# A change to a kernel

A Trainium2 kernel in Tile. Each change is traced through the code before it is run; then its result is given, and at the end why.

## The inputs

From the reference program:

~~~python
D_MODEL = 1024
BATCH = 1
SEQ = 512
DEPTH = 1
DEC_BATCH = 8
DEC_SEQ = 8
PAST_LEN = 4096
PAGE_SIZE = 128
M_HEADS = 4
M_HEAD_DIM = 128
M_WIDTH = M_HEADS * M_HEAD_DIM
M_CONV = 4
M_CHUNK = 64
R_HEADS = 8
R_HEAD_DIM = 64
R_WIDTH = R_HEADS * R_HEAD_DIM
R_DECAY_LORA = 64
R_A_LORA = 64
R_GATE_LORA = 128
R_COLS = 3 * R_WIDTH + R_DECAY_LORA + R_A_LORA + R_GATE_LORA
D_FF = 2816
F_CONV = 3
PLE_DIM = 256
EPS = 1e-6
GN_EPS = 64e-5
M_QK = 0
M_V = 2 * M_WIDTH
M_O = 3 * M_WIDTH
M_I = 4 * M_WIDTH
M_F = M_I + M_HEADS
M_END = M_F + M_HEADS
R_START = M_END
R_END = R_START + R_COLS
G_START = R_END
N_IN = G_START + 2 * D_MODEL
RC_R = 0
RC_K = R_WIDTH
RC_V = 2 * R_WIDTH
RC_W = 3 * R_WIDTH
RC_A = RC_W + R_DECAY_LORA
RC_G = RC_A + R_A_LORA
kernel_name = "mlstm_rwkv7_gated_hybrid_step"
_first_inputs = setup_inputs
_narrow_inputs = setup_inputs
~~~

## The kernel

This version passes the check below. Parts that the changes do not touch are left out, as marked.

~~~python
import math
import numpy as np
import concourse.bass as bass
from concourse import mybir
F32 = mybir.dt.float32
F32R = mybir.dt.float32r
AF = mybir.ActivationFunctionType
ALU = mybir.AluOpType
AX = mybir.AxisListType
PSUM = bass.MemoryType.PSUM
DRAM = bass.MemoryType.DRAM
P = 128
D = 1024
TP = 512
NB = 8
TS = 8
T = TP + NB * TS
HF = T // 2
KD = D // P
NFF = 22
RT = 14
EPS = 1e-6
# ... lines 23 to 29 stand in the diff
                  ("m_conv_w", 32), ("m_conv_b", 8), ("m_norm_g", 4), ("r_mix", 14),
                  ("r_w0", 4), ("r_a0", 4), ("r_kk", 4), ("r_ka", 4), ("r_rk", 4),
                  ("r_ln_g", 4), ("r_ln_b", 4), ("f_conv_w", 66), ("f_conv_b", 22),
                  ("i_bias", 1), ("f_bias", 1)):
    VEC[_name] = _n
    _n += _w
NV = _n
# ... lines 37 to 43 stand in the diff
def constants():
    c = np.zeros((P, NC_), np.float32)
    def put(name, a):
# ... lines 47 to 52 stand in the diff
    strict = (j[:, None] < j[None, :]).astype(np.float32)
    incl = (j[:, None] <= j[None, :]).astype(np.float32)
    same = (j[:, None] // 8 == j[None, :] // 8).astype(np.float32)
    ra = np.concatenate([incl, strict], 1)
    ar = np.concatenate([strict, incl], 1)
    put("mk0", np.concatenate([ra, ra], 0))
    put("mk1", np.concatenate([ar, ar], 0))
    ras = np.concatenate([incl * same, strict * same], 1)
# ... lines 61 to 74 stand in the diff
    st0 = ExitStack()
    def pool(stack, name, bufs=1, space=None, **kw):
# ... lines 77 to 79 left out
    with st0:
        cp = pool(st0, "const")
# ... lines 82 to 88 stand in the diff
        cst = cp.tile([P, NC_], F32, name="cst")
        def vcol(name, k=0, rows=P):
            return vec[0:rows, VEC[name] + k:VEC[name] + k + 1]
        def cc(name, w=P, rows=P, off=0):
            a = CST[name] + off
            return cst[0:rows, a:a + w]
        ident = cc("ident")
        ones = cc("ones")
        def wload(src, nk, m=P, pl=None, tags=("wh", "wl"), bufs=3):
            pl = pl or wp
            wr = wp.tile([P, 4, P], F32, tag="wr", name="wr", bufs=4)
            wh = pl.tile([P, 4, P], F32R, tag=tags[0], name="wh", bufs=bufs)
            wl = pl.tile([P, 4, P], F32R, tag=tags[1], name="wl", bufs=bufs)
            SY.dma_start(wr[:, 0:nk, 0:m], src)
# ... lines 103 to 115 stand in the diff
            if ws is None:
                ws = wpieces(src, n, m)
            if halves:
# ... lines 119 to 133 stand in the diff
        def split(pl, tag, src, bufs=1, scale=None):
            xh = pl.tile([P, T], F32R, tag=tag + "h", name=tag + "h", bufs=bufs)
            xl = pl.tile([P, T], F32R, tag=tag + "l", name=tag + "l", bufs=bufs)
            S.copy(xh, src)
            V.tensor_tensor(xl, src, xh, ALU.subtract)
            return xh, xl
# ... lines 140 to 145 left out
        def to_rows(pl, cols, g, tag, pt="m"):
            bc = pl.tile([P, 5, P], F32, tag=tag, name="bc")
# ... lines 148 to 154 left out
        def rms_half(pl, acc, hf, pt="m"):
# ... lines 156 to 179 left out
        def norm_half(pl, xt, acc, hf, gname, out, pt="m"):
# ... lines 181 to 197 left out
        stX = ExitStack()
# ... lines 199 to 203 left out
        d_y = [dr.tile([P, T], F32, name=f"d_y{m}") for m in range(8)]
# ... lines 205 to 220 left out
        mp = pool(stM, "mlstm", side="right", reuse_waits="tile")
        rp = pool(stR, "rwkv", reuse_waits="tile")
        def zeroed(pl, shape, name, val=0.0, dt=F32):
            t = pl.tile(shape, dt, name=name)
            G.memset(t, val)
            return t
# ... lines 227 to 230 left out
        m0 = mp.tile([4, NB], F32, name="m0")
# ... lines 232 to 235 left out
        omix = dv[:, 0:14]
        V.tensor_scalar(omix, vec[:, VEC["r_mix"]:VEC["r_mix"] + 14], -1.0, 1.0, ALU.mult, ALU.add)
# ... lines 238 to 249 left out
        def r_tile(j, tag, bufs=1):
            pss = dense(I["w_in"][j], xs1, halves=j == 12)
            zr = rp.tile([P, 585], F32, tag="zr", name="zr", bufs=2)
            G.memset(zr[:, 0:1], 0.0)
            zs = smp(zr, 1)
            G.tensor_copy(zs[:, :, 0], sts[:, j, :])
# ... lines 256 to 268 stand in the diff
        xgd = r_tile(13, "xgd")
        S.activation(xgd, xgd, AF.Tanh, scale=0.5)
        V.tensor_scalar(xgd, xgd, 0.5, 0.5, ALU.mult, ALU.add)
# ... lines 272 to 275 left out
        NPP = 1
        scr = [[dr.tile([18, 4160], F32, name=f"scr{i}{a}") for a in "qt"] for i in range(2)]
        zt = rp.tile([P, 585], F32, tag="zr", name="zscr", bufs=2)
        G.memset(zt, 0.0)
        for a in scr:
# ... lines 281 to 303 stand in the diff
                c = slice(hf * HF, (hf + 1) * HF)
                pw, pa = bank("r"), bank("r")
                TE.matmul(pw[:, 0:HF], lw[0:64, :], xwa[0:64, c], start=True, stop=True)
                TE.matmul(pa[:, 0:HF], lw[64:128, :], xwa[64:128, c], start=True, stop=True)
                S.activation(sp[:, c], pw[:, 0:HF], AF.Tanh, bias=hw0[:, p:p + 1], scale=0.5)
                S.activation(tha[:, c], pa[:, 0:HF], AF.Tanh, bias=ha0[:, p:p + 1], scale=0.5)
# ... lines 310 to 316 stand in the diff
            S.activation(Wp[:, :, 1:65], cs[:, 0:TP].rearrange("p (c x) -> p c x", c=8), AF.Exp, scale=sc)
            S.activation(Ws[:, :, 1:9], cs[:, TP:T].rearrange("p (c x) -> p c x", c=8), AF.Exp, scale=sc)
            winv = rp.tile([P, T], F32, tag="t4", name="winv")
            S.activation(winv, cs, AF.Exp, scale=-sc)
            sq = rp.tile([P, T], F32, tag="t2", name="sq")
# ... lines 322 to 326 left out
            for w, c, m in token_blocks():
                TE.matmul(pm[0:m, 2 * w:2 * w + 2], sq[:, c], cc("bones")[:, 0:128:64], start=True, stop=True)
            V.tensor_scalar(kc[:, 0:4, :], pm[:, 0:8].rearrange("p (w g) -> p w g", g=2), 1e-24, None, ALU.max)
# ... lines 330 to 340 stand in the diff
                return W[:, 0:520].rearrange("p (i s x) -> p i s x", i=4, s=2)[:, :, :, o:o + 64], Ws[:, :, o:o + 8]
            def put(t, inner, a, b, bs=None):
                d, ds = slots(t, inner)
                V.tensor_tensor(d, pr(a), b if bs is not None else pr(b), ALU.mult)
                if bs is None:
                    V.tensor_tensor(ds, a[:, TP:T], b[:, TP:T], ALU.mult)
                else:
                    V.tensor_tensor(ds.rearrange("p (b x) -> p b x", b=NB), a[:, TP:T].rearrange("p (b x) -> p b x", b=NB), bs, ALU.mult)
# ... lines 349 to 352 left out
            na = rp.tile([P, T], F32, tag="t2", name="na")
            V.tensor_scalar(na, tha, -0.5, -0.5, ALU.mult, ALU.add)
            V.tensor_tensor(na, na, winv, ALU.mult)
            put(BK, 1, nkk, na)
            k2 = rp.tile([P, T], F32, tag="t1", name="k2")
# ... lines 358 to 371 stand in the diff
                TE.matmul(out, BK[r, c * P:(c + 1) * P], AR[r, c * P:(c + 1) * P], start=True, stop=True)
            for par in range(2):
                pms = [bank("r"), bank("r")]
# ... lines 375 to 377 left out
                Gd = (G0, G1)[par]
                mk = cc(f"mk{par}").unsqueeze(1).to_broadcast([P, 4, P])
                for h in range(2):
                    V.tensor_tensor(Gd[:, h, 0:4, :], pms[h].rearrange("p (i x) -> p i x", i=4), mk, ALU.mult)
            pms = [bank("r"), bank("r")]
# ... lines 383 to 466 stand in the diff
            pmv = pm.rearrange("p (w x) -> p w x", w=4)
            S.copy(UV[0:64, 0:8:2, :], pmv[0:64])
# ... lines 469 to 595 stand in the diff
                S.activation(xf[:, c], pss[hf][32:36, 0:HF], AF.Identity, bias=vcol("f_bias", 0, 4))
            S.activation(t1, xf, AF.Abs)
            S.activation(t1, t1, AF.Exp, scale=-1.0)
# ... lines 599 to 627 left out
            s0 = mp.tile([4, NB], F32, name="s0")
# ... lines 629 to 631 left out
            V.tensor_tensor(s0x, cc("s0sel", 32, 4).rearrange("p (h b) -> p h b", h=4),
                            s0.unsqueeze(1).to_broadcast([4, 4, NB]), ALU.mult)
# ... lines 634 to 642 left out
            S.copy(colt[0:64, 4], pm[0:64, 0:P].rearrange("p (g x) -> p g x", g=4)[:, :, 0:4])
            for r, n0, n1 in ((slice(0, P), 0, 4), (slice(0, 64), 4, 5)):
                V.tensor_scalar(colt[r, n0:n1, 1, :], colt[r, n0:n1, 1, :], 0.5, None, ALU.mult)
# ... lines 646 to 652 stand in the diff
            evac_pad(z, pss, 3)
            G.tensor_copy(o_mconv[:, j, 0:3], z[:, TP:TP + 3])
            G.tensor_copy(o_mconv[:, j, 3:27].rearrange("p (b x) -> p b x", b=NB), zs[:, :, TS:TS + 3])
            y = mp.tile([P, 600], F32, tag="zy", name="zy", bufs=1)
            def w(i):
                return vcol("m_conv_w", 8 * i + j)
# ... lines 659 to 665 stand in the diff
            def sv(t):
                return t[:, TP:600].rearrange("p (b x) -> p b x", b=NB)[:, :, 3:11]
# ... lines 668 to 672 left out
        def mlstm_head(h):
            q = qk_tile(h, "q")
            k = qk_tile(4 + h, "k")
            pss = dense(I["w_in"][RT + 8 + h], xs1)
            v = mp.tile([P, T], F32, tag="zy", name="v", bufs=1)
# ... lines 678 to 690 left out
            og = mp.tile([P, T], F32, tag="og", name="og", bufs=1)
# ... lines 692 to 711 left out
            V.tensor_tensor(Es, pM[0:64, 0:64], cc("msmp", 64, 64), ALU.add)
# ... lines 713 to 715 left out
            QM = mp.tile([P, NB * 72], F32, tag="hn", name="QM")
# ... lines 717 to 733 left out
            hn = mp.tile([P, 5, P], F32, tag="hn", name="hn")
# ... lines 735 to 790 left out
        def gate(i):
            pss = dense(I["w_in"][RT + 16 + 8 * (i % 2) + i // 2], xs1)
            th = mp.tile([P, T], F32, tag="gst", name="gst", bufs=2)
            for hf in range(2):
                S.activation(th[:, hf * HF:(hf + 1) * HF], pss[hf][:, 0:HF], AF.Tanh, scale=0.5)
# ... lines 796 to 805 stand in the diff
            SY.dma_start(y, d_y[k])
            return split(pl, f"y{k % 4}", y)
        def gated(m, ab, xs, out):
            pss = dense(I["w_br"][m, :, 4 * ab:4 * ab + 4, :], xs)
            th = gp.tile([P, T], F32, tag="th", name="th", bufs=3)
# ... lines 811 to 825 left out
        for m in range(8):
# ... lines 827 to 829 left out
            xh = bp.tile([P, T], F32R, name=f"mgh{m}")
            xl = bp.tile([P, T], F32R, name=f"mgl{m}")
            S.activation(xh, yb, AF.Copy, scale=0.5)
# ... lines 833 to 839 stand in the diff
        for m in range(8):
# ... lines 841 to 867 left out
        for hf in range(2):
# ... lines 869 to 910 left out
        for hf in range(2):
# ... lines 912 to 921 left out
        for hf in range(2):
# ... lines 923 to 941 left out
def pack(i):
# ... lines 943 to 968 left out
    for n, c in VEC.items():
        if n in ("i_bias", "f_bias"):
            vec[0:4, c] = a["m_" + n][0]
        else:
            t = a[n].reshape(-1, P).T
# ... lines 974 to 979 stand in the diff
    o["st_m"] = np.ascontiguousarray(a["state_mlstm_m"][0].T)
# ... lines 981 to 983 left out
    S = a["state_rwkv_S"][0].reshape(NB, 4, 2, 64, 64)
# ... lines 985 to 1007 left out
def kernel(**inputs):
# ... lines 1009 to 1011 left out
    arrays = pack(inputs)
# ... lines 1013 to 1019 stand in the diff
~~~

## The check

Each version is built for the chip and then run in the instruction-level simulator with its race detector on. The run must end, and the outputs must be finite and agree with the reference within bounds. A version can fail by a data race, a semaphore race, a deadlock, NaN or inf, wrong values, a read of memory that it has not written, or a refusal by the build. The simulator fills memory that was never written with NaN and refuses most reads of bytes that still belong to an earlier tile. Tile gives a tile its slot at its first write; tiles of one tag take their slots in the order in which the code first writes them, while other ready work may be reordered; a deadlock over slots is found when the kernel is built.

## Change 1, to the kernel above

~~~diff
--- before.py
+++ after.py
@@ -23,7 +23,7 @@
 GN_EPS = 64e-5
 KSC = 128.0 ** -0.5
 DEC = math.exp(-0.5)
-PLAN = "r0 m0 g0 g1 r1 m1 g2 g3 r2 m2 g4 g5 r3 m3 g6 g7 g8 g9 g10 g11 g12 g13 g14 g15".split()
+PLAN = "x0 a0 b0 x1 a1 s0 c0 m0 b1 g0 g1 x2 a2 s1 c1 m1 b2 g2 g3 x3 a3 s2 c2 m2 b3 g4 g5 s3 c3 m3 g6 g7 g8 g9 g10 g11 g12 g13 g14 g15".split()
 VEC = {}
 _n = 0
 for _name, _w in (("norm1_g", 8), ("norm2_g", 8), ("ple_norm_g", 8), ("final_norm_g", 8),
@@ -37,7 +37,7 @@
 CST = {}
 _n = 0
 for _name, _w in (("ident", 128), ("ones", 128), ("bones", 128), ("mk0", 128), ("mk1", 128),
-                  ("mk2", 128), ("bmask", 8), ("msmp", 64), ("sel", 512), ("s0sel", 32)):
+                  ("mk2", 128), ("bmask", 8), ("msmp", 64), ("s0sel", 32), ("ident2", 64)):
     CST[_name] = _n
     _n += _w
 NC_ = _n
@@ -47,6 +47,7 @@
         c[:a.shape[0], CST[name]:CST[name] + a.shape[1]] = a
     put("ident", np.eye(P))
     put("ones", np.ones((P, P)))
+    put("ident2", np.concatenate([np.eye(64), np.eye(64)], 0))
     i = np.arange(P)
     put("bones", (i[:, None] // 64 == i[None, :] // 64).astype(np.float32))
     j = np.arange(64)
@@ -61,14 +62,16 @@
     put("mk2", np.concatenate([ras, ras], 0))
     put("bmask", ((i[:, None] % 64) // 8 == np.arange(8)[None, :]).astype(np.float32))
     put("msmp", (1.0 - incl * same) * np.float32(1e30))
-    sel = np.zeros((36, 4, P), np.float32)
     s0s = np.zeros((4, 4, 8), np.float32)
     for h in range(4):
-        sel[h, h] = sel[32 + h, h] = 1.0
         s0s[h, h] = 1.0
-    put("sel", sel.reshape(36, 512))
     put("s0sel", s0s.reshape(4, 32))
     return c
+def selectors():
+    sel = np.zeros((36, 4, P), np.float32)
+    for h in range(4):
+        sel[h, h] = sel[32 + h, h] = 1.0
+    return sel.reshape(36, 512)
 def build(tc, nc, I, O):
     from contextlib import ExitStack
     V, S, G, TE, SY = nc.vector, nc.scalar, nc.gpsimd, nc.tensor, nc.sync
@@ -82,7 +85,7 @@
         wp = pool(st0, "wts")
         ps = pool(st0, "ps", space=PSUM)
         dr = pool(st0, "dram", space=DRAM)
-        nbufs = {"d": 4, "r": 2, "m": 2}
+        nbufs = {"d": 3, "r": 2, "s": 1, "m": 2}
         def bank(tag="m", name="pm"):
             return ps.tile([P, 512], F32, tag=tag, name=name, bufs=nbufs[tag])
         vec = cp.tile([P, NV], F32, name="vec")
@@ -103,13 +106,6 @@
             S.copy(wh[:, 0:nk, 0:m], wr[:, 0:nk, 0:m])
             V.tensor_tensor(wl[:, 0:nk, 0:m], wr[:, 0:nk, 0:m], wh[:, 0:nk, 0:m], ALU.subtract)
             return wh, wl
-        def mm3(pss, wh, wl, j, m, xh, xl, start, stop):
-            for hf in range(2):
-                TE.matmul(pss[hf][0:m, 0:HF], wh[:, j, 0:m], xh[:, hf * HF:(hf + 1) * HF], start=start, stop=False)
-            for hf in range(2):
-                TE.matmul(pss[hf][0:m, 0:HF], wh[:, j, 0:m], xl[:, hf * HF:(hf + 1) * HF], start=False, stop=False)
-            for hf in range(2):
-                TE.matmul(pss[hf][0:m, 0:HF], wl[:, j, 0:m], xh[:, hf * HF:(hf + 1) * HF], start=False, stop=stop)
         def dense(src, xs, m=P, tag="d", halves=False, ws=None):
             pss = [bank(tag, "pd") for _ in range(2)]
             n = len(xs)
@@ -119,15 +115,16 @@
                 for hf in range(2):
                     dense_half(pss[hf], ws, xs, hf, m)
             else:
-                for k in range(n):
-                    mm3(pss, ws[k // 4][0], ws[k // 4][1], k % 4, m, xs[k][0], xs[k][1], k == 0, k == n - 1)
+                for k0 in range(0, n, 4):
+                    for hf in range(2):
+                        dense_half(pss[hf], ws, xs, hf, m, range(k0, min(n, k0 + 4)))
             return pss
         def wpieces(src, n, m=P, pl=None, tags=("wh", "wl"), bufs=3):
             return [wload(src[:, k0:min(n, k0 + 4), :], min(4, n - k0), m, pl, tags, bufs) for k0 in range(0, n, 4)]
-        def dense_half(pm, ws, xs, hf, m=P):
+        def dense_half(pm, ws, xs, hf, m=P, ks=None):
             c = slice(hf * HF, (hf + 1) * HF)
             n = len(xs)
-            for k in range(n):
+            for k in ks or range(n):
                 wh, wl = ws[k // 4]
                 for i, (w, x) in enumerate(((wh, xs[k][0]), (wh, xs[k][1]), (wl, xs[k][0]))):
                     TE.matmul(pm[0:m, 0:HF], w[:, k % 4, 0:m], x[:, c], start=k == 0 and i == 0, stop=k == n - 1 and i == 2)
@@ -256,13 +253,12 @@
             evac_pad(zr, pss, 1)
             G.tensor_copy(o_shift[:, j, 0:1], zr[:, TP:TP + 1])
             G.tensor_copy(o_shift[:, j, 1:9], zs[:, :, TS])
-            tm = rp.tile([P, 584], F32, tag="zt", name="zt", bufs=1)
-            S.activation(tm, zr[:, 1:585], AF.Copy, scale=omix[:, j:j + 1])
             xm = rp.tile([P, T], F32, tag=tag, name=tag, bufs=bufs)
-            V.scalar_tensor_tensor(xm[:, 0:TP], zr[:, 0:TP], vcol("r_mix", j), tm[:, 0:TP], ALU.mult, ALU.add)
-            V.scalar_tensor_tensor(
-                xm[:, TP:T].rearrange("p (b x) -> p b x", b=NB), zs[:, :, 0:TS], vcol("r_mix", j),
-                tm[:, TP:584].rearrange("p (b x) -> p b x", b=NB)[:, :, 1:9], ALU.mult, ALU.add)
+            xms = xm[:, TP:T].rearrange("p (b x) -> p b x", b=NB)
+            S.activation(xm[:, 0:TP], zr[:, 1:TP + 1], AF.Copy, scale=omix[:, j:j + 1])
+            S.activation(xms, zs[:, :, 1:9], AF.Copy, scale=omix[:, j:j + 1])
+            V.scalar_tensor_tensor(xm[:, 0:TP], zr[:, 0:TP], vcol("r_mix", j), xm[:, 0:TP], ALU.mult, ALU.add)
+            V.scalar_tensor_tensor(xms, zs[:, :, 0:TS], vcol("r_mix", j), xms, ALU.mult, ALU.add)
             return xm
         xwa = r_tile(12, "xwa")
         S.activation(xwa[0:64, :], xwa[0:64, :], AF.Tanh)
@@ -281,23 +277,18 @@
             for t in a:
                 SY.dma_start(t.rearrange("g x -> (g x)").rearrange("(p y) -> p y", y=585), zt)
         def whole(t, par):
-            return t[10 * par:10 + 8 * par, 0:4096].rearrange("g (s t) -> s g t", t=64)
+            return t[8 * par:min(18, 8 * par + 8), 0:4096].rearrange("g (s t) -> s g t", t=64)
         def blocks16(t):
             return t.rearrange("g (b x) -> g b x", x=1040)[:, :, 0:1024].rearrange("g b (s y) -> g b s y", y=64)[:, :, :, 0:16]
         WP = [zeroed(rp, [P, 592], f"WP_{i}", 1.0) for i in range(NPP)]
         YT = [zeroed(rp, [P, 5, P], f"YT_{i}") for i in range(NPP)]
-        SD = [zeroed(rp, [P, P], f"SD_{i}") for i in range(2)]
-        def rwkv_pair(p):
-            pb = p % NPP
-            xr = r_tile(p, "xr")
-            xk = r_tile(4 + p, "xk")
-            xv = r_tile(8 + p, "xv")
-            S0C = rp.tile([P, NB, 64], F32, tag="S0C", name="S0C")
-            SY.dma_start(S0C, I["st_S"][p])
+        pairs = [{} for _ in range(4)]
+        def rwkv_in(p):
+            pairs[p]["x"] = [r_tile(4 * i + p, t) for i, t in enumerate(("xr", "xk", "xv"))]
+        def rwkv_prep(p):
+            xr, xk, xv = pairs[p]["x"]
             lw = rp.tile([P, P], F32, tag="lw", name="lw")
             SY.dma_start(lw, I["lora_wa"][:, p * P:(p + 1) * P])
-            lg = rp.tile([P, P], F32, tag="lg", name="lg")
-            SY.dma_start(lg, I["lora_g"][:, p * P:(p + 1) * P])
             sp = rp.tile([P, T], F32, tag="t1", name="sp")
             tha = rp.tile([P, T], F32, tag="t3", name="tha")
             for hf in range(2):
@@ -310,7 +301,7 @@
             V.tensor_scalar(sp, sp, 1.0, None, ALU.add)
             cs = rp.tile([P, T], F32, tag="t2", name="cs")
             V.tensor_tensor_scan(cs, rmask, sp, 0.0, ALU.mult, ALU.add)
-            W = WP[pb]
+            W = WP[0]
             Wp = W[:, 0:520].rearrange("p (c x) -> p c x", c=8)
             Ws = W[:, 520:592].rearrange("p (c x) -> p c x", c=8)
             sc = -0.5 * DEC
@@ -330,11 +321,11 @@
             V.tensor_scalar(kc[0:64, 4, :], pm[0:64, 8:10], 1e-24, None, ALU.max)
             inv_sqrt(kc.rearrange("p w g -> p (w g)"), 10)
             scale_rows(nkk, xk, nkk_v[:, p:p + 1], to_rows(rp, kc, 2, "t2", "r"))
-            AR = rp.tile([P, 9 * P], F32, tag="AR", name="AR")
+            wl = rp.tile([P, 16], F32, tag="wl16", name="wl16", bufs=2)
+            G.tensor_copy(wl[:, 0:8], Wp[:, :, 64])
+            G.tensor_copy(wl[:, 8:16], Ws[:, :, 8])
+            AR = rp.tile([P, 9 * P], F32, tag="AR", name="AR", bufs=2)
             BK = rp.tile([P, 9 * P], F32, tag="BK", name="BK")
-            def slots(t, inner):
-                a = t[:, 0:1024].rearrange("p (i s x) -> p i s x", i=4, s=4)
-                return (a[:, :, 1:3, :] if inner else a[:, :, 0:4:3, :]), t[:, 1024 + 64 * inner:1024 + 64 * inner + 64]
             def pr(t):
                 return t[:, 0:TP].rearrange("p (i s x) -> p i s x", i=4, s=2)
             def Wv(o):
@@ -358,14 +349,15 @@
             S.activation(k2, tha, AF.Identity, scale=hka[:, p:p + 1], bias=oka[:, p:p + 1])
             V.tensor_tensor(k2, k2, xk, ALU.mult)
             put(BK, 0, k2, winv)
-            bon = rp.tile([P, T], F32, tag="bon", name="bon")
+            bon = rp.tile([P, T], F32, tag="bon", name="bon", bufs=2)
             V.scalar_tensor_tensor(bon, xr, vcol("r_rk", p), k2, ALU.mult, ALU.mult)
             for hf in range(2):
                 c = slice(hf * HF, (hf + 1) * HF)
                 pm = bank("r")
                 TE.matmul(pm[:, 0:HF], cc("bones"), bon[:, c], start=True, stop=True)
                 V.tensor_tensor(bon[:, c], pm[:, 0:HF], xv[:, c], ALU.mult)
-            G0 = rp.tile([P, 2, 5, P], F32, tag="G0", name="G0")
+            G0 = rp.tile([P, 2, 4, P], F32, tag="G0", name="G0")
+            G4 = rp.tile([P, 2, P], F32, tag="G4", name="G4", bufs=2)
             G1 = rp.tile([P, 2, 4, P], F32, tag="G1", name="G1")
             def gmat(out, h, c):
                 r = slice(64 * h, 64 * h + 64)
@@ -383,84 +375,27 @@
             for h in range(2):
                 gmat(pms[h][:, 0:P], h, 8)
             for h in range(2):
-                V.tensor_tensor(G0[:, h, 4, :], pms[h][:, 0:P], cc("mk2"), ALU.mult)
+                V.tensor_tensor(G4[:, h, :], pms[h][:, 0:P], cc("mk2"), ALU.mult)
             sn = dr.tile([18, 4160], F32, tag="sn", name="sn", bufs=2)
             for par in range(2):
                 base = 64 * (1 - par)
                 Gd = ((G0, G1)[par]).rearrange("p h i x -> p (h i) x")
                 SY.dma_start(whole(sn, par), Gd[base:base + 64, :, base:base + 64])
-            Nt = rp.tile([72, 16, 16], F32, tag="Z", name="Nt")
+            SY.dma_start(whole(sn, 2), G4[64:128, :, 64:128])
+            Nt = rp.tile([72, 16, 16], F32, tag="Nt", name="Nt")
             SY.dma_start(Nt, blocks16(sn))
-            Qd = rp.tile([72, 16, 16], F32, tag="Qd", name="Qd")
-            G.memset(Qd, 0.0)
-            G.memset(Qd.rearrange("q s t -> q (s t)")[:, 0:256:17], 1.0)
-            prd = rp.tile([72, 256], F32, tag="Z2", name="prd")
-            for t in range(1, 16):
-                pv = prd[:, 0:t * t].rearrange("q (j s) -> q j s", j=t)
-                V.tensor_tensor(pv, Qd[:, 0:t, 0:t], Nt[:, 0:t, t].unsqueeze(1).to_broadcast([72, t, t]), ALU.mult)
-                V.tensor_reduce(Qd[:, 0:t, t], pv, AX.X, ALU.add)
-            Td = rp.tile([72, 16, 16], F32, tag="Td", name="Td")
-            V.tensor_copy(Td, Qd.rearrange("q s t -> q t s"))
-            sq_, st_ = scr[p % 2]
-            SY.dma_start(blocks16(sq_), Qd)
-            SY.dma_start(blocks16(st_), Td)
-            Q = rp.tile([P, 2, 5, 64], F32, tag="QS", name="Q")
-            TT = rp.tile([P, 2, 4, 64], F32, tag="TS", name="TT")
-            X1 = rp.tile([P, 8, 64], F32, tag="Z2", name="X1")
-            G.memset(X1, 0.0)
-            for par in range(2):
-                base = 64 * (1 - par)
-                rows = slice(base, base + 64)
-                if par == 0:
-                    SY.dma_start(Q[rows].rearrange("p h i x -> p (h i) x"), whole(sq_, 0))
-                    for h in range(2):
-                        SY.dma_start(TT[rows, h], whole(st_, 0)[:, 5 * h:5 * h + 4, :])
-                else:
-                    for h in range(2):
-                        SY.dma_start(Q[rows, h, 0:4], whole(sq_, 1)[:, 4 * h:4 * h + 4, :])
-                    SY.dma_start(TT[rows].rearrange("p h i x -> p (h i) x"), whole(st_, 1))
-                for u in range(2):
-                    o = base + 32 * u
-                    Gd = (G0, G1)[par]
-                    G.tensor_copy(X1[o:o + 16].rearrange("p (h i) x -> p h i x", h=2)[:, :, :, 32 * u + 16:32 * u + 32],
-                                  Gd[o:o + 16, :, 0:4, o + 16:o + 32])
-            def each(fn):
-                for n in range(8):
-                    for par in range(2):
-                        fn(n, n // 4, n % 4, par, 64 * (1 - par))
-            pz = bank("r").rearrange("p (n x) -> p n x", n=8)
-            each(lambda n, h, i, par, b: TE.matmul(pz[b:b + 64, n, :], X1[b:b + 64, n, :], TT[b:b + 64, h, i, :], start=True, stop=True))
-            Z = rp.tile([P, 8, 64], F32, tag="Z", name="Z")
-            S.copy(Z, pz)
-            pq = bank("r").rearrange("p (n x) -> p n x", n=8)
-            each(lambda n, h, i, par, b: TE.matmul(pq[b:b + 64, n, :], Z[b:b + 64, n, :], Q[b:b + 64, h, i, :], start=True, stop=True))
-            pt = bank("r").rearrange("p (n x) -> p n x", n=16)
-            each(lambda n, h, i, par, b: TE.matmul(pt[b:b + 32, n, :], Q[b:b + 32, h, i, 0:32], Z[b:b + 32, n, 0:32], start=True, stop=True))
-            V.tensor_tensor(Q[:, :, 0:4, :], Q[:, :, 0:4, :], pq.rearrange("p (h i) x -> p h i x", h=2), ALU.add)
-            for par in range(2):
-                b = 64 * (1 - par)
-                V.tensor_tensor(TT[b:b + 32, :, :, 0:32], TT[b:b + 32, :, :, 0:32],
-                                pt[b:b + 32, 0:8, :].rearrange("p (h i) x -> p h i x", h=2), ALU.add)
-            pz = bank("r").rearrange("p (n x) -> p n x", n=16)
-            each(lambda n, h, i, par, b: TE.matmul(pz[b + 32:b + 64, n, :], (G0, G1)[par][b:b + 32, h, i, b + 32:b + 64],
-                                                   TT[b:b + 32, h, i, 0:32], start=True, stop=True))
-            Z2 = rp.tile([P, 8, 32], F32, tag="Z2", name="Z2")
-            for par in range(2):
-                b = 64 * (1 - par)
-                S.copy(Z2[b + 32:b + 64], pz[b + 32:b + 64, 0:8, :])
-            pq = bank("r").rearrange("p (n x) -> p n x", n=16)
-            each(lambda n, h, i, par, b: TE.matmul(pq[b:b + 32, n, :], Z2[b + 32:b + 64, n, :], Q[b + 32:b + 64, h, i, 32:64], start=True, stop=True))
-            for par in range(2):
-                b = 64 * (1 - par)
-                S.copy(Q[b:b + 32, :, 0:4, 32:64], pq[b:b + 32, 0:8, :].rearrange("p (h i) x -> p h i x", h=2))
-            BT = rp.tile([P, 9, P], F32, tag="BT", name="BT")
-            for c0 in (0, 4, 8):
+            BT = rp.tile([P, 8, P], F32, tag="BT", name="BT")
+            B8 = rp.tile([P, P], F32, tag="B8", name="B8", bufs=2)
+            for c0 in (0, 4):
                 pm = bank("r")
-                n = min(4, 9 - c0)
-                for c in range(c0, c0 + n):
+                for c in range(c0, c0 + 4):
                     TE.transpose(pm[:, (c - c0) * P:(c - c0 + 1) * P], BK[:, c * P:(c + 1) * P], ident)
-                S.copy(BT[:, c0:c0 + n, :], pm[:, 0:n * P].rearrange("p (c x) -> p c x", c=n))
-            UV = rp.tile([P, 9, P], F32, tag="UV", name="UV")
+                S.copy(BT[:, c0:c0 + 4, :], pm.rearrange("p (c x) -> p c x", c=4))
+            pm = bank("r")
+            TE.transpose(pm[:, 0:P], BK[:, 1024:1152], ident)
+            S.copy(B8, pm[:, 0:P])
+            UV = rp.tile([P, 8, P], F32, tag="UV", name="UV")
+            U8 = rp.tile([P, P], F32, tag="U8", name="U8", bufs=2)
             pm = bank("r")
             for w in range(4):
                 TE.transpose(pm[:, w * P:(w + 1) * P], xv[:, w * P:(w + 1) * P], ident)
@@ -469,127 +404,250 @@
             S.copy(UV[64:128, 1:8:2, :], pmv[64:128])
             pm = bank("r")
             TE.transpose(pm[0:64, 0:P], xv[:, TP:T], ident)
-            S.copy(UV[0:64, 8, :], pm[0:64, 0:P])
-            Y = YT[pb]
-            for c in range(9):
-                par = c % 2
-                i = c // 2
-                Gd = (G0, G1)[par]
-                hi = 64 * (1 - par)
-                lo = 64 * par
-                px = bank("r")[:, 0:P]
-                if c == 8:
-                    pa = bank("r")
-                    arv = AR[:, 1024:1152].rearrange("p (s b x) -> p b s x", s=2, b=NB)
-                    for b in range(NB):
-                        for h in range(2):
-                            f = slice(64 * h, 64 * h + 64)
-                            TE.matmul(pa[f, 16 * b:16 * b + 16], S0C[f, b, :], arv[f, b], start=True, stop=True)
-                    XT = rp.tile([P, 2, NB, 8], F32, tag="SW", name="XT", bufs=2)
-                    S.copy(XT.rearrange("p s b x -> p b s x"), pa[:, 0:P].rearrange("p (b s x) -> p b s x", b=NB, s=2))
-                    TE.matmul(px, XT.rearrange("p s b x -> p (s b x)"), ident, start=True, stop=True)
-                elif c > 0:
-                    TE.matmul(px, AR[:, c * P:(c + 1) * P], SD[c % 2], start=True, stop=True)
-                Xs = rp.tile([P, P], F32, tag="Xs", name="Xs", bufs=2)
+            S.copy(U8[0:64, :], pm[0:64, 0:P])
+            XA = rp.tile([P, 8, P], F32, tag="BK", name="XA")
+            for c0 in (0, 4):
+                pm = bank("r")
+                for c in range(c0, c0 + 4):
+                    TE.transpose(pm[:, (c - c0) * P:(c - c0 + 1) * P], AR[:, c * P:(c + 1) * P], ident)
+                pv = pm.rearrange("p (i q x) -> p i q x", i=2, q=2)
+                for par in range(2):
+                    b = 64 * (1 - par)
+                    for h in range(2):
+                        i0 = 4 * h + c0 // 2
+                        S.copy(XA[b:b + 64, i0:i0 + 2, 64:128], pv[b:b + 64, :, par, 64 * h:64 * h + 64])
+            px = bank("r").rearrange("p (n x) -> p n x", n=8)
+            each(lambda n, h, i, par, b: TE.matmul(
+                px[b:b + 64, n, :], (G0, G1)[par][64 - b:128 - b, h, i, b:b + 64],
+                UV[64 - b:128 - b, 2 * i + par, 64 * h:64 * h + 64], start=True, stop=True))
+            S.copy(XA[:, :, 0:64], px)
+            pairs[p].update(AR=AR, wl=wl, bon=bon, G0=G0, G1=G1, G4=G4, Nt=Nt, BT=BT, B8=B8, UV=UV, U8=U8, XA=XA)
+        def each(fn):
+            for n in range(8):
+                for par in range(2):
+                    fn(n, n // 4, n % 4, par, 64 * (1 - par))
+        def slots(t, inner):
+            a = t[:, 0:1024].rearrange("p (i s x) -> p i s x", i=4, s=4)
+            return (a[:, :, 1:3, :] if inner else a[:, :, 0:4:3, :]), t[:, 1024 + 64 * inner:1024 + 64 * inner + 64]
+        def rwkv_mid(p):
+            AR, wl, G0, G1, Nt, BT, UV, XA = (pairs[p][n] for n in ("AR", "wl", "G0", "G1", "Nt", "BT", "UV", "XA"))
+            Qd = rp.tile([72, 16, 16], F32, tag="Qd", name="Qd")
+            G.memset(Qd, 0.0)
+            G.memset(Qd.rearrange("q s t -> q (s t)")[:, 0:256:17], 1.0)
+            prd = rp.tile([72, 256], F32, tag="prd", name="prd")
+            for t in range(1, 16):
+                pv = prd[:, 0:t * t].rearrange("q (j s) -> q j s", j=t)
+                V.tensor_tensor(pv, Qd[:, 0:t, 0:t], Nt[:, 0:t, t].unsqueeze(1).to_broadcast([72, t, t]), ALU.mult)
+                V.tensor_reduce(Qd[:, 0:t, t], pv, AX.X, ALU.add)
+            Td = rp.tile([72, 16, 16], F32, tag="Td", name="Td")
+            V.tensor_copy(Td, Qd.rearrange("q s t -> q t s"))
+            sq_, st_ = scr[p % 2]
+            SY.dma_start(blocks16(st_), Td)
+            SY.dma_start(blocks16(sq_), Qd)
+            Q = rp.tile([P, 2, 4, 64], F32, tag="QS", name="Q")
+            TT = rp.tile([P, 2, 4, 64], F32, tag="TS", name="TT")
+            X1 = rp.tile([P, 8, 64], F32, tag="Z2", name="X1")
+            G.memset(X1, 0.0)
+            for par in range(2):
+                b = 64 * (1 - par)
+                SY.dma_start(TT[b:b + 64].rearrange("p h i x -> p (h i) x"), whole(st_, par))
+            for par in range(2):
+                b = 64 * (1 - par)
+                SY.dma_start(Q[b:b + 64].rearrange("p h i x -> p (h i) x"), whole(sq_, par))
+            Q4 = rp.tile([P, 2, 64], F32, tag="Q4", name="Q4", bufs=2)
+            SY.dma_start(Q4[64:128], whole(sq_, 2))
+            for par in range(2):
+                for u in range(2):
+                    o = 64 * (1 - par) + 32 * u
+                    G.tensor_copy(X1[o:o + 16].rearrange("p (h i) x -> p h i x", h=2)[:, :, :, 32 * u + 16:32 * u + 32],
+                                  (G0, G1)[par][o:o + 16, :, 0:4, o + 16:o + 32])
+            pz = bank("s").rearrange("p (n x) -> p n x", n=8)
+            each(lambda n, h, i, par, b: TE.matmul(pz[b:b + 64, n, :], X1[b:b + 64, n, :], TT[b:b + 64, h, i, :], start=True, stop=True))
+            Z = rp.tile([P, 8, 64], F32, tag="Z", name="Z")
+            S.copy(Z, pz)
+            pt = bank("s").rearrange("p (n x) -> p n x", n=16)
+            each(lambda n, h, i, par, b: TE.matmul(pt[b:b + 32, n, :], Q[b:b + 32, h, i, 0:32], Z[b:b + 32, n, 0:32], start=True, stop=True))
+            for par in range(2):
+                b = 64 * (1 - par)
+                V.tensor_tensor(TT[b:b + 32, :, :, 0:32], TT[b:b + 32, :, :, 0:32],
+                                pt[b:b + 32, 0:8, :].rearrange("p (h i) x -> p h i x", h=2), ALU.add)
+            pq = bank("s").rearrange("p (n x) -> p n x", n=8)
+            each(lambda n, h, i, par, b: TE.matmul(pq[b:b + 64, n, :], Z[b:b + 64, n, :], Q[b:b + 64, h, i, :], start=True, stop=True))
+            V.tensor_tensor(Q, Q, pq.rearrange("p (h i) x -> p h i x", h=2), ALU.add)
+            pz = bank("s").rearrange("p (n x) -> p n x", n=16)
+            each(lambda n, h, i, par, b: TE.matmul(pz[b + 32:b + 64, n, :], (G0, G1)[par][b:b + 32, h, i, b + 32:b + 64],
+                                                   TT[b:b + 32, h, i, 0:32], start=True, stop=True))
+            Z2 = rp.tile([P, 8, 32], F32, tag="Z2", name="Z2")
+            for par in range(2):
+                b = 64 * (1 - par)
+                S.copy(Z2[b + 32:b + 64], pz[b + 32:b + 64, 0:8, :])
+            pq = bank("s").rearrange("p (n x) -> p n x", n=16)
+            each(lambda n, h, i, par, b: TE.matmul(pq[b:b + 32, n, :], Z2[b + 32:b + 64, n, :], Q[b + 32:b + 64, h, i, 32:64], start=True, stop=True))
+            for par in range(2):
+                b = 64 * (1 - par)
+                S.copy(Q[b:b + 32, :, 0:4, 32:64], pq[b:b + 32, 0:8, :].rearrange("p (h i) x -> p h i x", h=2))
+            At = rp.tile([P, 8, 64], F32, tag="At", name="At")
+            for h in range(2):
+                pu = bank("s").rearrange("p (i x) -> p i x", i=4)
+                for i in range(4):
+                    for par in range(2):
+                        b = 64 * (1 - par)
+                        TE.matmul(pu[b:b + 64, i, :], Q[b:b + 64, h, i, :], XA[b:b + 64, 4 * h + i, :], start=True, stop=True)
+                for par in range(2):
+                    b = 64 * (1 - par)
+                    S.copy(UV[b:b + 64, par:8:2, 64 * h:64 * h + 64], pu[b:b + 64, :, 0:64])
+                V.tensor_copy(At[:, 4 * h:4 * h + 4, :], pu[:, :, 64:128])
+            Y = YT[0]
+            for h in range(2):
+                f = slice(64 * h, 64 * h + 64)
+                py = bank("s").rearrange("p (i x) -> p i x", i=8)
+                for i in range(4):
+                    for par in range(2):
+                        TE.matmul(py[64 * par:64 * par + 64, i, :], (G0, G1)[par][:, h, i, 64 * par:64 * par + 64], UV[:, 2 * i + par, f], start=True, stop=True)
+                V.tensor_copy(Y[:, 0:4, f], py[:, 0:4, :])
+            RT_ = rp.tile([P, 8, 64], F32, tag="Rt", name="Rt")
+            RTv = RT_.rearrange("p (i q) x -> p i q x", i=4)
+            Rv = slots(AR, 0)[0]
+            for par in range(2):
+                b = 64 * (1 - par)
+                pm = bank("s").rearrange("p (c x) -> p c x", c=8)
+                for i in range(4):
+                    for h in range(2):
+                        f = slice(64 * h, 64 * h + 64)
+                        TE.matmul(pm[f, i, :], At[b:b + 64, 4 * h + i, :], (G0, G1)[par][b:b + 64, h, i, 64 - b:128 - b], start=True, stop=True)
+                V.tensor_tensor(RTv[:, :, par, :], pm[:, 0:4, :], Rv[:, :, par, :], ALU.add)
+            WL = wl[:, 0:8].unsqueeze(2).to_broadcast([P, 8, 64])
+            pn = bank("s").rearrange("p (c x) -> p c x", c=8)
+            for c in range(8):
                 for h in range(2):
                     f = slice(64 * h, 64 * h + 64)
-                    TE.matmul(px[hi:hi + 64, f], Gd[lo:lo + 64, h, i, hi:hi + 64], UV[lo:lo + 64, c, f], start=c == 0, stop=True, skip_group_check=c > 0)
-                xr_ = slice(hi, hi + 64) if c == 0 else slice(0, P)
-                V.tensor_copy(Xs[xr_, :], px[xr_, :])
-                pu = bank("r")[:, 0:P]
+                    TE.matmul(pn[f, c, :], BT[:, c, f], UV[:, c, f], start=True, stop=True)
+            Ns = rp.tile([P, 8, 64], F32, tag="Ns", name="Ns")
+            V.tensor_tensor(Ns, pn, WL, ALU.mult)
+            MT = rp.tile([P, 8, 64], F32, tag="MT", name="MT")
+            MTv = MT.rearrange("p (i q) x -> p i q x", i=4)
+            for par in range(2):
+                b = 64 * (1 - par)
+                pm = bank("s").rearrange("p (c x) -> p c x", c=8)
+                for i in range(4):
+                    for h in range(2):
+                        f = slice(64 * h, 64 * h + 64)
+                        TE.matmul(pm[f, i, :], At[b:b + 64, 4 * h + i, :], BT[b:b + 64, 2 * i + par, f], start=True, stop=True)
+                V.tensor_tensor(MTv[:, :, par, :], pm[:, 0:4, :], cc("ident2", 64).unsqueeze(1).to_broadcast([P, 4, 64]), ALU.add)
+            pairs[p].update(MT=MT, Ns=Ns, RT=RT_, Q4=Q4)
+        def rwkv_smp(p):
+            AR, wl, G4, B8, U8, Q4 = (pairs[p][n] for n in ("AR", "wl", "G4", "B8", "U8", "Q4"))
+            Y4 = rp.tile([64, P], F32, tag="Y4", name="Y4", bufs=2)
+            S0C = rp.tile([P, NB, 64], F32, tag="S0C", name="S0C")
+            SY.dma_start(S0C, I["st_S"][p])
+            pa = bank("r")
+            arv = AR[:, 1024:1152].rearrange("p (s b x) -> p b s x", s=2, b=NB)
+            for b in range(NB):
                 for h in range(2):
                     f = slice(64 * h, 64 * h + 64)
-                    TE.matmul(pu[hi:hi + 64, f], Q[hi:hi + 64, h, i, :], Xs[hi:hi + 64, f], start=True, stop=True)
-                S.copy(UV[hi:hi + 64, c, :], pu[hi:hi + 64, :])
-                py = bank("r")[:, 0:P]
+                    TE.matmul(pa[f, 16 * b:16 * b + 16], S0C[f, b, :], arv[f, b], start=True, stop=True)
+            XT = rp.tile([P, 2, NB, 8], F32, tag="XT", name="XT")
+            S.copy(XT.rearrange("p s b x -> p b s x"), pa[:, 0:P].rearrange("p (b s x) -> p b s x", b=NB, s=2))
+            px = bank("r")[:, 0:P]
+            TE.matmul(px, XT.rearrange("p s b x -> p (s b x)"), ident, start=True, stop=True)
+            for h in range(2):
+                f = slice(64 * h, 64 * h + 64)
+                TE.matmul(px[64:128, f], G4[0:64, h, 64:128], U8[0:64, f], start=False, stop=True, skip_group_check=True)
+            Xs = rp.tile([P, P], F32, tag="Xs", name="Xs")
+            V.tensor_copy(Xs, px)
+            pu = bank("r")[:, 0:P]
+            for h in range(2):
+                f = slice(64 * h, 64 * h + 64)
+                TE.matmul(pu[64:128, f], Q4[64:128, h, :], Xs[64:128, f], start=True, stop=True)
+            S.copy(U8[64:128, :], pu[64:128, :])
+            py = bank("r")[:, 0:P]
+            for h in range(2):
+                f = slice(64 * h, 64 * h + 64)
+                TE.matmul(py[0:64, f], G4[:, h, 0:64], U8[:, f], start=True, stop=True)
+            V.tensor_tensor(Y4, py[0:64, :], Xs[0:64, :], ALU.add)
+            pS = bank("r")
+            for h in range(2):
+                f = slice(64 * h, 64 * h + 64)
+                UVM = rp.tile([P, NB, 64], F32, tag="UVM", name="UVM")
+                V.tensor_tensor(UVM, U8[:, f].unsqueeze(1).to_broadcast([P, NB, 64]),
+                                cc("bmask", 8).unsqueeze(2).to_broadcast([P, NB, 64]), ALU.mult)
+                TE.matmul(pS[f, :], B8[:, f], UVM, start=True, stop=True)
+            V.tensor_tensor(S0C, S0C, pS.rearrange("p (b x) -> p b x", b=NB), ALU.add)
+            V.tensor_tensor(S0C, S0C, wl[:, 8:16].unsqueeze(2).to_broadcast([P, NB, 64]), ALU.mult)
+            SY.dma_start(O["o_S_s"][p], S0C)
+            pairs[p]["Y4"] = Y4
+        def rwkv_out(p):
+            wl, bon, MT, Ns, RT_, Y4 = (pairs[p][n] for n in ("wl", "bon", "MT", "Ns", "RT", "Y4"))
+            Y = YT[0]
+            G.tensor_copy(Y[0:64, 4, :], Y4)
+            lg = rp.tile([P, P], F32, tag="lg", name="lg")
+            SY.dma_start(lg, I["lora_g"][:, p * P:(p + 1) * P])
+            Sa = rp.tile([P, 9, 64], F32, tag="Sa", name="Sa")
+            V.tensor_copy(Sa[:, 1, :], Ns[:, 0, :])
+            for c in range(1, 8):
+                pS = bank("s")
                 for h in range(2):
                     f = slice(64 * h, 64 * h + 64)
-                    TE.matmul(py[lo:lo + 64, f], Gd[:, h, i, lo:lo + 64], UV[:, c, f], start=True, stop=True)
-                if c == 0:
-                    V.tensor_copy(Y[lo:lo + 64, i, :], py[lo:lo + 64, :])
-                else:
-                    V.tensor_tensor(Y[lo:lo + 64, i, :], py[lo:lo + 64, :], Xs[lo:lo + 64, :], ALU.add)
-                if c < 8:
-                    pS = bank("r")[:, 0:P]
-                    TE.matmul(pS, BT[:, c, :], UV[:, c, :], start=True, stop=True)
-                    if c == 7:
-                        Sn = rp.tile([P, 64], F32, tag="So", name="So")
-                    else:
-                        Sn = SD[(c + 1) % 2]
-                    wl = W[:, c * 65 + 64:c * 65 + 65]
-                    if c > 0:
-                        SW = rp.tile([P, P], F32, tag="SW", name="SW", bufs=2)
-                        S.activation(SW, SD[c % 2], AF.Copy, scale=wl)
-                    for h in range(2):
-                        f = slice(64 * h, 64 * h + 64)
-                        o = Sn[f, f] if c < 7 else Sn[f, :]
-                        if c == 0:
-                            V.tensor_scalar(o, pS[f, f], wl[f], None, ALU.mult)
-                        else:
-                            V.scalar_tensor_tensor(o, pS[f, f], wl[f], SW[f, f], ALU.mult, ALU.add)
-                    if c == 7:
-                        SY.dma_start(O["o_S_p"][p], Sn)
-                else:
-                    pS = bank("r")
-                    for h in range(2):
-                        f = slice(64 * h, 64 * h + 64)
-                        UVM = rp.tile([P, NB, 64], F32, tag=f"t{4 + h}", name="UVM")
-                        V.tensor_tensor(UVM, UV[:, 8, f].unsqueeze(1).to_broadcast([P, NB, 64]),
-                                        cc("bmask", 8).unsqueeze(2).to_broadcast([P, NB, 64]), ALU.mult)
-                        TE.matmul(pS[f, :], BT[:, 8, f], UVM, start=True, stop=True)
-                    pv = pS.rearrange("p (b x) -> p b x", b=NB)
-                    V.tensor_tensor(S0C, S0C, pv, ALU.add)
-                    V.tensor_tensor(S0C, S0C, Ws[:, :, 8:9].to_broadcast([P, NB, 64]), ALU.mult)
-                    SY.dma_start(O["o_S_s"][p], S0C)
+                    TE.matmul(pS[f, 0:64], MT[f, c, :], Sa[f, c, :], start=True, stop=True)
+                V.scalar_tensor_tensor(Sa[:, c + 1, :], pS[:, 0:64], wl[:, c:c + 1], Ns[:, c, :], ALU.mult, ALU.add)
+            SY.dma_start(O["o_S_p"][p], Sa[:, 8, :])
+            for h in range(2):
+                f = slice(64 * h, 64 * h + 64)
+                py = bank("s").rearrange("p (i x) -> p i x", i=8)
+                for c in range(1, 8):
+                    TE.matmul(py[64 * (c % 2):64 * (c % 2) + 64, c // 2, :], RT_[f, c, :], Sa[f, c, :], start=True, stop=True)
+                V.tensor_tensor(Y[64:128, 0, f], Y[64:128, 0, f], py[64:128, 0, :], ALU.add)
+                V.tensor_tensor(Y[:, 1:4, f], Y[:, 1:4, f], py[:, 1:4, :], ALU.add)
             Yg = Y.rearrange("p w (h x) -> p (w h) x", h=2)
             s1 = rp.tile([P, 10], F32, tag="s1", name="s1")
             V.tensor_reduce(s1, Yg, AX.X, ALU.add)
             V.tensor_scalar(s1, s1, 1.0 / 64, None, ALU.mult)
             V.tensor_tensor(Yg, Yg, s1.unsqueeze(2).to_broadcast([P, 10, 64]), ALU.subtract)
-            yq = rp.tile([P, 10, 64], F32, tag="t3", name="yq")
+            yq = rp.tile([P, 10, 64], F32, tag="Sa", name="yq")
             S.activation(yq, Yg, AF.Square)
             s2 = rp.tile([P, 10], F32, tag="s2", name="s2")
             V.tensor_reduce(s2, yq, AX.X, ALU.add)
             V.tensor_scalar(s2, s2, 1.0 / 64, GN_EPS, ALU.mult, ALU.add)
             inv_sqrt(s2, 10)
             V.tensor_tensor(Yg, Yg, s2.unsqueeze(2).to_broadcast([P, 10, 64]), ALU.mult)
-            yc = rp.tile([P, T], F32, tag="yc", name="yc")
-            pm = bank("r")
+            pm = bank("s")
             for w in range(4):
                 TE.transpose(pm[:, w * P:(w + 1) * P], Y[:, w, :], ident)
-            S.activation(yc[:, 0:TP], pm, AF.Identity, scale=vcol("r_ln_g", p), bias=vcol("r_ln_b", p))
-            pm = bank("r")
+            V.scalar_tensor_tensor(bon[:, 0:TP], pm, vcol("r_ln_g", p), bon[:, 0:TP], ALU.mult, ALU.add)
+            pm = bank("s")
             TE.transpose(pm[:, 0:64], Y[0:64, 4, :], ident[0:64, 0:64])
-            S.activation(yc[:, TP:T], pm[:, 0:64], AF.Identity, scale=vcol("r_ln_g", p), bias=vcol("r_ln_b", p))
-            V.tensor_tensor(yc, yc, bon, ALU.add)
+            V.scalar_tensor_tensor(bon[:, TP:T], pm[:, 0:64], vcol("r_ln_g", p), bon[:, TP:T], ALU.mult, ALU.add)
             for hf in range(2):
                 c = slice(hf * HF, (hf + 1) * HF)
-                pm = bank("r")
+                pm = bank("s")
                 TE.matmul(pm[:, 0:HF], lg, xgd[:, c], start=True, stop=True)
-                V.tensor_tensor(yc[:, c], pm[:, 0:HF], yc[:, c], ALU.mult)
-            SY.dma_start(d_y[4 + p], yc)
+                V.scalar_tensor_tensor(bon[:, c], bon[:, c], vcol("r_ln_b", p), pm[:, 0:HF], ALU.add, ALU.mult)
+            SY.dma_start(d_y[4 + p], bon)
         rowm = mp.tile([4, T], F32, tag="kt", name="rowm")
         G.memset(rowm, 1.0)
         G.memset(rowm[:, 0:1], 0.0)
         G.memset(rowm[:, TP:T].rearrange("p (b x) -> p b x", b=NB)[:, :, 0], 0.0)
-        rown = mp.tile([4, T], F32, tag="hn", name="rown")
+        rown = mp.tile([4, T], F32, tag="zq", name="rown", bufs=1)
         G.memset(rown, 0.0)
         G.memset(rown[:, 0:1], -1e30)
         G.memset(rown[:, TP:T].rearrange("p (b x) -> p b x", b=NB)[:, :, 0], -1e30)
-        RQ = zeroed(mp, [P, T], "RQ")
+        RQ = mp.tile([P, T], F32, tag="gst", name="RQ", bufs=2)
+        G.memset(RQ, 0.0)
         Mrow = mp.tile([36, T], F32R, name="Mrow")
         selr = mp.tile([36, 512], F32R, name="selr")
         colt = mp.tile([P, 5, 4, 4], F32, name="colt")
         s0b = mp.tile([P, 32], F32, name="s0b")
         V1 = [zeroed(mp, [P, 5, 129], f"V1_{i}", 1.0) for i in range(1)]
         def mlstm_rows():
-            S.copy(selr, cst[0:36, CST["sel"]:CST["sel"] + 512])
+            sel = mp.tile([36, 512], F32, tag="zy", name="sel")
+            SY.dma_start(sel, I["sel"])
+            S.copy(selr, sel)
             pss = dense(I["w_if"], xs1, 64)
             def row(name):
                 return mp.tile([4, T], F32, tag=name, name=name)
             def srow(t):
                 return t[:, TP:T].rearrange("p (b x) -> p b x", b=NB)
-            li, xf, bc, t1, t2 = row("q"), row("k"), row("og"), row("zy"), row("zth")
+            li, xf, bc, t1, t2 = row("q"), row("k"), row("og"), row("zy"), row("hn")
             for hf in range(2):
                 c = slice(hf * HF, (hf + 1) * HF)
                 S.activation(li[:, c], pss[hf][0:4, 0:HF], AF.Identity, bias=vcol("i_bias", 0, 4))
@@ -646,7 +704,7 @@
                 V.tensor_scalar(colt[r, n0:n1, 3, :], colt[r, n0:n1, 3, :], 0.5 * KSC, None, ALU.mult)
         def qk_tile(j, tag):
             pss = dense(I["w_in"][RT + j], xs1)
-            z = mp.tile([P, 603], F32, tag="zq", name="zq", bufs=2)
+            z = mp.tile([P, 603], F32, tag="zq", name="zq", bufs=1)
             G.memset(z[:, 0:3], 0.0)
             zs = smp(z, 3)
             G.tensor_copy(zs[:, :, 0:3], stm[:, j, :].rearrange("p (b x) -> p b x", b=NB))
@@ -659,7 +717,7 @@
             S.activation(y, z[:, 3:603], AF.Identity, scale=w(3), bias=vcol("m_conv_b", j))
             for i in range(3):
                 V.scalar_tensor_tensor(y, z[:, i:i + 600], w(i), y, ALU.mult, ALU.add)
-            th = mp.tile([P, 600], F32, tag="zth", name="zth", bufs=1)
+            th = mp.tile([P, 600], F32, tag="hn", name="zth", bufs=1)
             S.activation(th, y, AF.Tanh, scale=0.5)
             o = mp.tile([P, T], F32, tag=tag, name=tag, bufs=1)
             V.scalar_tensor_tensor(o[:, 0:TP], th[:, 0:TP], 1.0, y[:, 0:TP], ALU.add, ALU.mult)
@@ -796,10 +854,11 @@
             SY.dma_start(d_th[i], th)
         mlstm_rows()
         for step in PLAN:
-            (rwkv_pair, mlstm_head, gate)["rmg".index(step[0])](int(step[1:]))
+            (rwkv_in, rwkv_prep, rwkv_mid, rwkv_smp, rwkv_out, mlstm_head, gate)["xabscmg".index(step[0])](int(step[1:]))
         SY.dma_start(O["o_shift"], o_shift)
         SY.dma_start(O["o_mconv"], o_mconv)
         stM.close()
+        stX.close()
         gp = pool(stG, "mrg", side="right", reuse_waits="tile")
         def load_split(pl, k):
             y = gp.tile([P, T], F32, tag="yin", name="yin", bufs=2)
@@ -833,7 +892,6 @@
             V.scalar_tensor_tensor(xl, yb, 0.5, xh, ALU.mult, ALU.subtract)
             mgs.append((xh, xl))
         stG.close()
-        stX.close()
         stF = ExitStack()
         rpool = pool(stF, "res", side="right", reuse_waits="tile")
         x1 = []
@@ -974,6 +1032,7 @@
             vec[:, c:c + t.shape[1]] = t
     o["vec"] = vec
     o["cst"] = constants()
+    o["sel"] = selectors()
     o["st_mconv"] = np.ascontiguousarray(a["state_mlstm_conv"][0].transpose(2, 0, 1).reshape(KD, P, 24).transpose(1, 0, 2))
     o["st_fconv"] = np.ascontiguousarray(a["state_ffn_conv"][0].transpose(2, 0, 1).reshape(NFF, P, 16).transpose(1, 0, 2))
     o["st_shift"] = np.ascontiguousarray(a["state_rwkv_shift"][0].T.reshape(RT, P, NB).transpose(1, 0, 2))
@@ -1013,7 +1072,7 @@
     nc = _bacc.Bacc("TRN2", target_bir_lowering=False, num_devices=1)
     I = {k: nc.dram_tensor("i_" + k, v.shape, F32, kind="ExternalInput").ap() for k, v in arrays.items()}
     O = {k: nc.dram_tensor(k, s, F32, kind="ExternalOutput").ap() for k, s in OUTS.items()}
-    with _tile.TileContext(nc) as tc:
+    with _tile.TileContext(nc, schedule_with_timeline_sim=True) as tc:
         build(tc, nc, I, O)
     r = _run(nc, [{"i_" + k: v for k, v in arrays.items()}], core_ids=[0])
     return unpack({k: r.results[0][k] for k in OUTS})
~~~

### Trace

1. Hunks in order.
- PLAN: 24 steps become x/a/b/s/c/m/g steps.
- CST: `sel` leaves, `ident2` (64 columns) enters; `selectors()` becomes input `sel`.
- `nbufs`: d 4→3, new s 1, r and m stay 2.
- `dense`: `mm3` goes; `dense_half` takes `ks`.
- `r_tile`: `tm` goes; `xm` is updated in place.
- `whole`: DRAM rows are now 0:8, 8:16, 16:18.
- `rwkv_pair` splits into in, prep, mid, smp and out, with many tags; the serial chunk recurrence becomes transition matrices `MT`, `Ns`, `Rt`.
- mlstm: `rown`→zq, `RQ`→gst, `t2` and `zth`→hn, `sel` in zy, zq to 1 buffer.
- `stX.close()` moves up; `schedule_with_timeline_sim=True`.

2. PSUM: 3+2+1+2 = 8 banks of 2 KiB, exactly the eight banks the Trainium skill's PSUM page gives. `dense` holds two d banks, so three are enough for one call. The left-out feed-forward lines may use d; they are not printed.

3. Does `dense` starve on weight slots? With n=8, `wpieces` gives two pieces and wh/wl have 3 slots. With a longer n, k0=0 runs both halves and frees piece 0 before k0=4 needs another piece. `start=k == 0 and i == 0` fires once per half-bank, `stop` at k=n-1. Each half has its own bank, so the interleaving clears no other group's bits.

4. `r_tile`: old `tm[:,TP:584]` at [b,1:9] is zr[513+9b+1+x]; `zs[:, :, 1:9]` names the same bytes. `xm` is written in full by the two activations (512 + 64 columns) before V reads it. Equal result.

5. DRAM layout: `whole(t,0)` takes t[0:8], par 1 t[8:16], par 2 t[16:min(18,24)]=t[16:18]. `Gd` is `"p h i x -> p (h i) x"` with i=4, hence 8 groups; `G4[64:128, :, 64:128]` has 2. All 18 rows of `sn` are written in columns 0:4096. The last `blocks16` element read is 3·1040+15·64+15 = 4095, inside. `scr` is zero-filled (128·585 = 18·4160) and only diagonal blocks are overwritten. `Q4` is raw, as slot 4 of the old `Q` was, since the old correction touched only 0:4.

6. Who writes `XA`? It takes tag BK, first written after the last BK transpose. For c0=4, h=1, par=1: b=0, i0=6, rows 0:64, n=6:8, columns 64:128. Over c0, h and par all eight n and both row halves are covered; `S.copy(XA[:, :, 0:64], px)` fills the rest. The px matmuls read UV[64-b:128-b, 2i+par], par 0 rows 0:64 of even chunks, par 1 rows 64:128 of odd ones; those are the value rows just copied. Closed.

7. Is the algebra the old recurrence? Old: U = Qᵀ(AᵀS + G_loᵀV), S' = w(S + BᵀU'), with U' the combined UV. Now `pu` holds Qᵀ[Xloc | Aᵀ] = [U0 | At]. `MT` = Atᵀ·B_hi + I is lhsT [k,k'], so the product with `Sa` gives S + B_hiᵀ At S. `Ns` = w·BᵀUV0. `Sa[c+1] = pS*wl + Ns` is therefore the old update. `RT_` = Atᵀ G[hi, lo] + R, and `slots(AR, 0)` picks blocks 0 and 3, even R and odd R. For c=1, S1 = Ns[0], since the initial prefill state is zero. Trips c=1, 4, 7 write Sa 2, 5, 8; slot 0 is never read. The out additions read py[64:128,0] (c=1) and [:,1:4] (c=2..7), all written. Equal.

8. Do TensorE row tiles collide within a bank? The skill's PSUM page says different row tiles of one tiling mode may not write one bank × quadrant together. `RT_` and `MT` use operands at rows b and outputs at f; each par has its own `bank("s")`. `py` in out is per h, rows f only. `pu` and `px` pair one row half with one output half. `pn` uses all 128 rows. In smp `pa` pairs f with f. `px` in smp follows a full-array matmul with a half-row one on 64:128, whose `start=False` adds where the first set the bits. Each pair shares its row group or writes different quadrants.

9. Reordering in mid: `pt` is now consumed before `pq` because s has one slot. `pt` uses the old `Q`, and `Q` is updated only after `pq`; TT's update does not feed `pq`. The same operands reach each product. Each tile's reader is traced before the next s tile's first write, so the single slot drains.

10. Lifetimes across PLAN. a1 comes before s0 and c0: AR, wl, bon, G4, B8, U8 have two slots, and a2 follows c0. G0, G1, BT, UV, XA, Nt have one slot, read last in b0; a1 follows b0. a2 follows b1, a3 follows b2. MT, Ns, Rt and YT[0] are written in b1, after c0. Q4 and Y4 have two. x1 follows a0, the last reader of xr, xk, xv. None of these tiles needs a slot whose reader comes later in the code.

11. Values in out: bon becomes pm·ln_g+bon, then (bon+ln_b)·lora, matching the old (y·g+b+bon)·lora. `Y[0:64,4]` comes from `Y4`; Y[64:128,4] stays at its initial zero through mean and scale. `yq` takes Sa's slot after the state DMA and the py matmuls. Every Vector instruction has at most one PSUM tensor; GpSimd copies (`wl`, `Y4`, `X1`) touch SBUF only.

12. mlstm tags: `sel` is loaded and copied before `t1` takes zy. `rown` leaves zq before m0 if its readers are in `mlstm_rows`. `RQ` shares gst with gates. Its readers stand in left-out lines. Rows and `colt` are built in `mlstm_rows`, before g0; an unseen later reader is not assumed.

13. `stX.close()`: xs1 feeds `r_tile(12)`, `r_tile(13)` and the `w_if` product before the PLAN loop, and the x, m and g steps in PLAN; merge uses `load_split` outputs.

14. Space: one-slot additions At, Rt, Ns, MT, UVM (2 KiB each), a second AR (4.5 KiB) and bon set against removal of zt, yc, SD, sel, zth, one zq and RQ leave about 10 KiB net growth. The total cannot be formed from printed lines.

15. Weighing: the riskiest new access is the one-slot s bank with the `MT`/`Rt` products, closed by the per-par `bank("s")` and the order of readers. Residual doubt lies in SBUF space and in unseen readers of `RQ`. The forecast is a pass.

Verdict before the run: it passes the check (chance of passing: 73 in 100).

### Result

The version passed the check.

## Why change 1 passed

A near version failed with a data race:

~~~text
PsumBankConflict: PSUM bank conflict (core 0): PE WRITE(pm_1211) and the earlier PE WRITE(pm_1211) both use PSUM bank 7, partitions 64-95, and nothing orders them: the earlier instruction is PE instruction #862 and engine PE is only synchronized with PE instructions through #858. PSUM collision: two Tensor Engine matmuls from different row tiles (stationary operands at SBUF partitions 0 and 64, tiling mode 64x64) write the same PSUM bank quadrant (partitions 64-127 and 64-127) without ordering. The PE array runs different row tiles of one tiling mode concurrently; on trn2 this is NRT error 1004 (PSUM_COLLISION) at 4 or more fp32 columns per matmul and silently wrong sums at 1-2 columns.
[cut]
~~~

From that version to this one:

~~~diff
--- before.py
+++ after.py
@@ -498,9 +498,4 @@
                     S.copy(UV[b:b + 64, par:8:2, 64 * h:64 * h + 64], pu[b:b + 64, :, 0:64])
                 V.tensor_copy(At[:, 4 * h:4 * h + 4, :], pu[:, :, 64:128])
-            def quads(fn):
-                for i in range(4):
-                    for x in range(2):
-                        for par in range(2):
-                            fn((x + par) % 2, i, par, 64 * (1 - par), 64 * ((x + par) % 2))
             Y = YT[0]
             for h in range(2):
@@ -511,9 +506,15 @@
                         TE.matmul(py[64 * par:64 * par + 64, i, :], (G0, G1)[par][:, h, i, 64 * par:64 * par + 64], UV[:, 2 * i + par, f], start=True, stop=True)
                 V.tensor_copy(Y[:, 0:4, f], py[:, 0:4, :])
-            pm = bank("s").rearrange("p (c x) -> p c x", c=8)
-            quads(lambda h, i, par, b, f: TE.matmul(
-                pm[f:f + 64, 2 * i + par, :], At[b:b + 64, 4 * h + i, :], (G0, G1)[par][b:b + 64, h, i, 64 - b:128 - b], start=True, stop=True))
             RT_ = rp.tile([P, 8, 64], F32, tag="Rt", name="Rt")
-            V.tensor_tensor(RT_.rearrange("p (i s) x -> p i s x", i=4), pm.rearrange("p (i s) x -> p i s x", i=4), slots(AR, 0)[0], ALU.add)
+            RTv = RT_.rearrange("p (i q) x -> p i q x", i=4)
+            Rv = slots(AR, 0)[0]
+            for par in range(2):
+                b = 64 * (1 - par)
+                pm = bank("s").rearrange("p (c x) -> p c x", c=8)
+                for i in range(4):
+                    for h in range(2):
+                        f = slice(64 * h, 64 * h + 64)
+                        TE.matmul(pm[f, i, :], At[b:b + 64, 4 * h + i, :], (G0, G1)[par][b:b + 64, h, i, 64 - b:128 - b], start=True, stop=True)
+                V.tensor_tensor(RTv[:, :, par, :], pm[:, 0:4, :], Rv[:, :, par, :], ALU.add)
             WL = wl[:, 0:8].unsqueeze(2).to_broadcast([P, 8, 64])
             pn = bank("s").rearrange("p (c x) -> p c x", c=8)
@@ -524,9 +525,14 @@
             Ns = rp.tile([P, 8, 64], F32, tag="Ns", name="Ns")
             V.tensor_tensor(Ns, pn, WL, ALU.mult)
-            pm = bank("s").rearrange("p (c x) -> p c x", c=8)
-            quads(lambda h, i, par, b, f: TE.matmul(
-                pm[f:f + 64, 2 * i + par, :], At[b:b + 64, 4 * h + i, :], BT[b:b + 64, 2 * i + par, f:f + 64], start=True, stop=True))
             MT = rp.tile([P, 8, 64], F32, tag="MT", name="MT")
-            V.tensor_tensor(MT, pm, cc("ident2", 64).unsqueeze(1).to_broadcast([P, 8, 64]), ALU.add)
+            MTv = MT.rearrange("p (i q) x -> p i q x", i=4)
+            for par in range(2):
+                b = 64 * (1 - par)
+                pm = bank("s").rearrange("p (c x) -> p c x", c=8)
+                for i in range(4):
+                    for h in range(2):
+                        f = slice(64 * h, 64 * h + 64)
+                        TE.matmul(pm[f, i, :], At[b:b + 64, 4 * h + i, :], BT[b:b + 64, 2 * i + par, f], start=True, stop=True)
+                V.tensor_tensor(MTv[:, :, par, :], pm[:, 0:4, :], cc("ident2", 64).unsqueeze(1).to_broadcast([P, 4, 64]), ALU.add)
             pairs[p].update(MT=MT, Ns=Ns, RT=RT_, Q4=Q4)
         def rwkv_smp(p):
~~~

The riskiest place is the new `RT_` and `MT` products in `rwkv_mid`. Each takes operands at partitions `b` (64 or 0) and writes outputs at `f` (0 or 64), so both row tiles need both output halves.

In each product the near version put both row tiles into one `pm` through `quads`. By hand for i=0, its calls give (b,f) = (64,0), (0,64), (64,64), (0,0). The second and third write partitions 64–127 of one bank from row tiles 0 and 64. The message reports that pair of tiles and partitions; whether it arose in the `RT_` or the `MT` block is not named.

The rule is in the message and on the Trainium skill's PSUM page: different row tiles of one tiling mode may not write one bank quadrant at the same time, and software must order them.

Here `pm = bank("s")` stands inside `for par in range(2)`, so one tile sees one `b` only. Since `nbufs` gives `"s": 1`, the second `pm` is the same physical bank. What orders the two is the slot: `V.tensor_tensor(RTv[:, :, par, :], ...)`, or its `MTv` twin, must read the first tile before the second is written.

Elsewhere `pu` writes at `b` from rows `b`, so its row tiles land in different quadrants, and `py` in `rwkv_out` is made per `h`.

The trace in hindsight. Steps 8 and 9 decided it: step 8 asked the row-tile question for `RT_` and `MT`, and step 9 gave the draining single slot. The "own `bank("s")`" of step 8 is a new tile on the one physical slot, so it needs step 9 to order the pars. One figure is wrong: the tiles that step 14 lists come to 16.75 KiB added and about 14.5 KiB removed, a net growth near 2.3 KiB and not 10; tiles it does not list, such as `Sa`, `Nt`, `prd` and the two slots of `G4`, add more. The result settles the doubts of steps 13 and 14: the early `stX.close()` and the SBUF growth pass. Step 2 (feed-forward use of d), step 12 (readers of `RQ` and `rown`), step 13 (pool side) and step 14 (total) rested on left-out lines. The simulator pass settles nothing about a chip run.

To carry over. When matmuls of one tiling mode with operands at different start partitions share a PSUM bank, list (row tile, output quadrant) for each call; where two row tiles meet in one bank quadrant, find what orders them, as here the read and slot wait between two tiles.
